# A change to a kernel

A Trainium2 kernel in raw Bass. Each change is traced through the code before it is run; then its result is given, and at the end why.

## The inputs

From the reference program:

~~~python
D_MODEL = 1024
BATCH = 1
SEQ = 2048
DEPTH = 1
DEC_BATCH = 1
DEC_SEQ = 512
PAST_LEN = 128
GRID_W = 64
ATT_HEADS = 8
ATT_HEAD_DIM = 64
D_ATT = ATT_HEADS * ATT_HEAD_DIM
WIN_ROWS = 8
WIN_COLS = 16
SSM_HEADS = 8
SSM_HEAD_DIM = 64
D_SSM = SSM_HEADS * SSM_HEAD_DIM
SSM_GROUPS = 2
D_STATE = 128
D_CONV = 5
CHUNK = 128
D_MIX = D_ATT + D_SSM
CONV_CH = D_SSM + 2 * SSM_GROUPS * D_STATE
D_IN_PROJ = 3 * D_ATT + D_SSM + CONV_CH + 2 * SSM_HEADS
D_FF = ((8 * D_MODEL + 3 * 256 - 1) // (3 * 256)) * 256
EPS = 1e-6
kernel_name = 'hymba_natten_ssd_encoder'
_drawn_inputs = setup_inputs
def setup_inputs(seed: int = 0) -> dict:
    key = jax.random.key(seed)
    ks = jax.random.split(key, 24)
    f32 = jnp.float32
    L = DEPTH
    def nrm(k, shape, scale):
        return jax.random.normal(k, shape, f32) * scale
    def gain(k, shape):
        return 1.0 + 0.05 * jax.random.normal(k, shape, f32)
    def dt_bias(k):
        u = jax.random.uniform(k, (L, SSM_HEADS), f32)
        dt = jnp.exp(u * (math.log(0.1) - math.log(0.001)) + math.log(0.001))
        return dt + jnp.log(-jnp.expm1(-dt))
    return {
        'x_prompt': jax.random.normal(ks[0], (BATCH, SEQ, D_MODEL), f32),
        'x_sample': jax.random.normal(ks[1], (DEC_BATCH, DEC_SEQ, D_MODEL), f32),
        'norm1_w': gain(ks[2], (L, D_MODEL)),
        'w_in': nrm(ks[3], (L, D_MODEL, D_IN_PROJ), D_MODEL ** -0.5),
        'q_norm_w': gain(ks[4], (L, ATT_HEAD_DIM)),
        'k_norm_w': gain(ks[5], (L, ATT_HEAD_DIM)),
        'rpb': nrm(ks[6], (L, ATT_HEADS, 2 * WIN_ROWS - 1, 2 * WIN_COLS - 1), 0.1),
        'conv_w': nrm(ks[7], (L, D_CONV, CONV_CH), D_CONV ** -0.5),
        'conv_b': nrm(ks[8], (L, CONV_CH), 0.01),
        'dt_bias_f': dt_bias(ks[9]),
        'dt_bias_b': dt_bias(ks[10]),
        'A_log_f': jnp.log(jax.random.uniform(ks[11], (L, SSM_HEADS), f32, 1.0, 16.0)),
        'A_log_b': jnp.log(jax.random.uniform(ks[12], (L, SSM_HEADS), f32, 1.0, 16.0)),
        'D_skip': gain(ks[13], (L, SSM_HEADS)),
        'ssm_norm_w': gain(ks[14], (L, D_SSM)),
        'w_out': nrm(ks[15], (L, D_MIX, D_MODEL), D_MIX ** -0.5),
        'norm2_w': gain(ks[16], (L, D_MODEL)),
        'w_gate': nrm(ks[17], (L, D_MODEL, D_FF), D_MODEL ** -0.5),
        'w_up': nrm(ks[18], (L, D_MODEL, D_FF), D_MODEL ** -0.5),
        'w_down': nrm(ks[19], (L, D_FF, D_MODEL), D_FF ** -0.5),
    }
def setup_inputs(seed=0):
    import zlib
    import numpy as np
    out = dict(_drawn_inputs(seed))
    spreads = {}
    factors = {'q_norm_w': 8.0, 'k_norm_w': 8.0, 'rpb': 6.425, 'conv_b': 6.035, 'D_skip': 6.128}
    for name, (base, spread) in spreads.items():
        noise = np.random.default_rng([zlib.crc32(name.encode()), seed]).standard_normal(out[name].shape)
        drawn = base * np.exp(spread * noise) if base else spread * noise
        out[name] = __import__('jax').numpy.asarray(drawn.astype(out[name].dtype))
    for name, factor in factors.items():
        out[name] = (out[name] * factor).astype(out[name].dtype)
    return out
~~~

## The kernel

This version passes the check below. Parts that the changes do not touch are left out, as marked.

~~~python
from contextlib import ExitStack, contextmanager
import concourse.bass as bass
from concourse import mybir
ALU = mybir.AluOpType
ACT = mybir.ActivationFunctionType
AX_X = mybir.AxisListType.X
F32 = mybir.dt.float32
F32R = mybir.dt.float32r
BF16 = mybir.dt.bfloat16
P = 128
D_MODEL = 1024
D_FF = 2816
TB = 512
SEQ, DEC_SEQ = 2048, 512
T = SEQ + DEC_SEQ
NTB = T // TB
KD = D_MODEL // P
KF = D_FF // P
TT = TB // P
HEADS = 8
HEAD = 64
# ... lines 22 to 31 left out
PR, PC = 4 + 2 * WIN_ROWS - 1 + 4, 16 + 2 * WIN_COLS - 1 + 16
# ... lines 33 to 36 left out
FP = KF // 2
PAIR_TILES = [(q, q + 4) for q in range(4)] + [(q + 4, q + 8) for q in range(4, 8)] + [(q + 8, q + 10) for q in (8, 9)]
# ... lines 39 to 43 left out
    def sem(name):
        held.append(nc.alloc_semaphore(prefix + name))
        return held[-1]
# ... lines 47 to 49 left out
def split_products(pe, out, w_hi, w_lo, x_hi, x_lo, first, last, resumed=False):
# ... lines 51 to 53 left out
def in_proj_phase(nc, x, w_in, cols, qk_w, bias_pad, copies, ident_dram, w_ffn, w_down, q_s, k_s, v_s, z_s, dtT, xbcT, xcT,
# ... lines 55 to 60 left out
    LAST = D_IN_PROJ - P
    KH = KD // 2
    KX = CONV_CH // P
    HALO = D_CONV // 2
    CB = 4
    LAST_CONVS = (3, 3, 2, 2, 3, 1, 2, 0)
    OPS = 7
    with ExitStack() as ctx:
        def sb(name, shape, dt=F32):
            return ctx.enter_context(nc.sbuf_tensor("i_" + name, shape, dt))
        sem = ctx.enter_context(phase_semaphores(nc, "i_"))
        def some(name, n):
            return [sem(f"{name}{i}") for i in range(n)]
        ident = sb("ident", [P, P])
        par_cols = sb("cols", [P, KD, 8])
# ... lines 76 to 166 left out
        def convs(tb, s, conv):
            if isinstance(tb, int) and tb == NTB - 1:
                both = [(tb - 1, j) for j in range(KX)] + [(tb, j) for j in range(KX)]
                behind = [sum(LAST_CONVS[:max(0, n - 4)]) for n in (s, s + 1)]
# ... lines 171 to 176 left out
        def _(sp):
# ... lines 178 to 183 left out
            def load_slot(tb, s):
# ... lines 185 to 187 left out
                if s < 4:
                    dst = raw[:, par].rearrange("p (k c) -> p k c", k=KD)
                    src = w_src[:, :, XBC0 + 2 * P * s:XBC0 + 2 * P * (s + 1)]
                else:
                    c0, k0 = COL[s - s % 2], KH * (s % 2)
                    dst = raw[:, par].rearrange("p (k c) -> p k c", k=KH)
                    src = w_src[:, k0:k0 + KH, c0:c0 + TB]
# ... lines 195 to 224 left out
            def store(tb, s, conv):
                if s < 4:
                    for ft in (2 * s, 2 * s + 1):
                        u, w = ft % 4, tb * USES + ft // 4
                        sp.wait_ge(ev_ready[u], w + 1)
                        sp.dma_start(xbcT[ft * P:(ft + 1) * P, bass.ds(xbc_col(tb), TB)], ev[:, u]) \
                          .then_inc(ev_stored[u], 16)
                if s == 3:
                    sp.wait_ge(dt_loaded, 32)
                    sp.wait_ge(dt_ev_ready, tb + 1)
                    sp.dma_start(dtT[:, bass.ds(tb * TB, TB)], dt_ev[P - 2 * HEADS:P]).then_inc(dt_stored, 16)
                if s % 2 and s > 4:
                    store_rows(tb, s, {5: z_s, 7: v_s, 9: q_s, 11: k_s}[s])
# ... lines 238 to 261 left out
        def _(act):
# ... lines 263 to 270 left out
            def x_squares(tb, u):
                act.wait_ge(x_loaded[u], 16 * (tb + 1))
                act.wait_ge(x_sq_done, TT * tb + u)
                act.activation(junk[:], x_t[:, u], ACT.Square, accum_out=x_ss[:, u:u + 1]).then_inc(x_sq_done, 1)
            def make_rstd(tb):
                act.preload_act_table_set(LOG_EXP)
                act.wait_ge(x_sq_done, TT * (tb + 1))
                act.activation(x_ln[:], x_ss[:], ACT.Ln, scale=1.0 / D_MODEL, bias=eps[:]).then_inc(x_ln_done, 1)
                act.wait_ge(x_ln_done, tb)
                act.wait_ge(xn_done, TT * tb)
                act.activation(x_rstd[:], x_ln[:], ACT.Exp, scale=-0.5).then_inc(x_rstd_done, 1)
            def first_rstd(u):
# ... lines 283 to 285 left out
                act.activation(junk[:], x_t[:, u], ACT.Square, accum_out=x_ss[:, col]).then_inc(x_sq_done, 1)
# ... lines 287 to 290 left out
                act.activation(x_rstd[:, col], x_ln[:, col], ACT.Exp, scale=-0.5).then_inc(first_rstd_done, 1)
            def h_high(tb, u):
                tok = slice(u * P, (u + 1) * P)
                act.wait_ge(h_f_done, TT * tb + u + 1)
                act.copy(h_hi[:, :, tok], h_f[:, :, tok]).then_inc(h_hi_done, 1)
# ... lines 296 to 312 left out
            def head_rstd(tb, s, u):
                m = tb * 2 + (s - 9) // 2
                act.wait_ge(ss_done[u], m + 1)
                act.activation(ss_ln[:, u], ss[:, u], ACT.Ln, scale=1.0 / HEAD, bias=eps[:]).then_inc(ln_done[u], 1)
                act.wait_ge(ln_done[u], m + 1)
                act.activation(rstd[:, u], ss_ln[:, u], ACT.Exp, scale=-0.5).then_inc(rstd_done[u], 1)
            def token_block(tb, more, conv):
                for s in range(SLOTS):
                    if s + 1 < SLOTS or more:
                        split_slot(tb, s + 1)
                    if s < 4:
                        for ft in (2 * s, 2 * s + 1):
# ... lines 325 to 327 left out
                            act.copy(ev[:, u], acc[:, u]).then_inc(ev_ready[u], 1)
                    if s == 3:
                        act.wait_ge(dt_ready, tb + 1)
                        act.wait_ge(dt_stored, 16 * tb)
                        act.copy(dt_ev[96:P], ps_dt[96:P]).then_inc(dt_ev_ready, 1)
# ... lines 333 to 373 left out
            act.copy(dt_hi[:], dt_raw[:]).then_inc(dt_hi_done, 1)
            blocks(act, token_block)
        @block.vector
        def _(dve):
# ... lines 378 to 382 left out
            def scale_x(tb, u):
# ... lines 384 to 387 left out
                dve.tensor_scalar(x_t[:, u], x_t[:, u], x_rstd[:, u:u + 1], None, ALU.mult).then_inc(xn_done, 1)
            def gain_h(tb, u):
                dve.wait_ge(h_turned, TT * tb + u + 1)
                dve.wait_ge(h_lo_done, TT * tb)
                dve.tensor_tensor(h_f[:, :, u * P:(u + 1) * P], turn_bank(tb, u),
                                  par_cols[:, :, 0:1].broadcast_to([P, KD, P]), ALU.mult).then_inc(h_f_done, 1)
# ... lines 394 to 475 left out
        def _(pool):
# ... lines 477 to 499 left out
            def make_ops(n):
                buf = n % 2
                pool.wait_ge(ops_loaded[buf], 32 * (n // 2 + 1))
                first, second, third, fourth = (ops[:, buf, q] for q in range(4, 8))
                if n < 2 * FP:
                    a21, a11, a12, a22 = (ops[:, buf, q] for q in range(4))
                    pool.tensor_tensor(first, a21, a22, ALU.add).then_inc(ops_made, 1)
                    pool.tensor_tensor(third, a11, a21, ALU.subtract).then_inc(ops_made, 1)
                    pool.wait_ge(ops_made, 4 * n + 1)
                    pool.tensor_tensor(second, first, a11, ALU.subtract).then_inc(ops_made, 1)
                    pool.wait_ge(ops_made, 4 * n + 3)
                    pool.tensor_tensor(fourth, a12, second, ALU.subtract).then_inc(ops_made, 1)
                else:
                    b11, b12, b21, b22 = (ops[:, buf, q] for q in range(4))
                    pool.tensor_tensor(first, b12, b11, ALU.subtract).then_inc(ops_made, 1)
                    pool.tensor_tensor(third, b22, b12, ALU.subtract).then_inc(ops_made, 1)
                    pool.wait_ge(ops_made, 4 * n + 1)
                    pool.tensor_tensor(second, b22, first, ALU.subtract).then_inc(ops_made, 1)
# ... lines 518 to 520 left out
                dst = w_ops[n // 2, n % 2] if n < 2 * FP else wd_ops[n - 2 * FP]
                pool.dma_start(dst, ops[:, buf, 4:8]).then_inc(ops_stored[buf], 16)
# ... lines 523 to 552 left out
        def _(pe):
# ... lines 554 to 562 left out
            def token_block(tb, more, conv):
                pe.wait_ge(h_lo_done, TT * (tb + 1))
                for s in range(SLOTS):
                    par = s % 2
                    pe.wait_ge(slot_lo_done[par], tb * (SLOTS // 2) + s // 2 + 1)
                    if s < 4:
                        hi = w_hi[:, par].rearrange("p (k c) -> p k c", k=KD)
                        lo = w_lo[:, par].rearrange("p (k c) -> p k c", k=KD)
                        for half in range(2):
# ... lines 572 to 574 left out
                            for k in range(KD):
                                last = split_products(pe, acc[:, u], hi[:, k, c], lo[:, k, c], h_hi[:, k], h_lo[:, k],
# ... lines 577 to 585 left out
                    if s >= 4:
                        kh = s % 2
                        hi = w_hi[:, par].rearrange("p (k c) -> p k c", k=KH)
                        lo = w_lo[:, par].rearrange("p (k c) -> p k c", k=KH)
                        for u in range(TT):
                            tok = slice(u * P, (u + 1) * P)
                            if kh == 0:
                                pe.wait_ge(ev_ready[u], tb * USES + USE[s])
                            for k in range(KH):
                                last = split_products(pe, acc[:, u], h_hi[:, kh * KH + k, tok], h_lo[:, kh * KH + k, tok],
                                                      hi[:, k], lo[:, k], kh + k == 0, kh * KH + k == KD - 1)
# ... lines 597 to 608 left out
def attention_phase(nc, q_s, k_s, v_s, copies, masks, ident_dram, mixT):
    NT = 20
    COLT = 4
    BANDS = NT // COLT
    NTOK = T // P
    FIRST = [0, 1, 3, 5, 8]
    COUNT = [3, 4, 4, 3, 2]
    BIAS_ROW = [4, 0, 0, 0, 4]
    COL = [0, 8, 24, 32]
# ... lines 618 to 624 stand in the diff
    BR, BC = 16, 48
    with ExitStack() as ctx:
        def sb(name, shape, dt=F32):
            return ctx.enter_context(nc.sbuf_tensor("a_" + name, shape, dt))
        sem = ctx.enter_context(phase_semaphores(nc, "a_"))
        def some(name, n):
            return [sem(f"{name}{i}") for i in range(n)]
        ident = sb("ident", [P, P])
        qa = [sb(f"qa{i}", [P, T], F32R) for i in range(2)]
        qb = [sb(f"qb{i}", [P, T], F32R) for i in range(2)]
        ka = [sb(f"ka{i}", [P, T], F32R) for i in range(2)]
        kb = [sb(f"kb{i}", [P, T], F32R) for i in range(2)]
        v = sb("v", [P, 2, COLT * KG, HEAD])
        q_raw = sb("q_raw", [P, 2, NTOK, 2, HEAD])
        k_raw = sb("k_raw", [P, 2, NTOK, 2, HEAD])
        bias = sb("bias", [P, 2, BR, BC])
        prob = sb("prob", [P, 4, TB])
# ... lines 642 to 655 stand in the diff
        first_loaded = some("first_loaded", BANDS)
        v_loaded = some("v_loaded", 2)
        bias_loaded = some("bias_loaded", 2)
        qa_high = sem("qa_high")
        q_turned = sem("q_turned")
        k_turned = sem("k_turned")
        qa_out = sem("qa_out")
        qb_out = sem("qb_out")
        ka_out = sem("ka_out")
        kb_out = sem("kb_out")
        scored = sem("scored")
        score_seen = sem("score_seen")
        topped = sem("topped")
# ... lines 669 to 679 stand in the diff
                eng.wait_ge(s, n)
        def pairs(eng, body):
            body(0, True, False)
            with eng.Fori(1, HEADS // 2 - 1) as i:
                body(i, False, False)
            body(HEADS // 2 - 1, False, True)
        def number(head):
# ... lines 687 to 692 stand in the diff
            if a >= lag:
                return head, a - lag
            if first and head[1] == 0:
                return None
            return ((head[0], 0) if head[1] == 1 else (head[0] - 1, 1)), a - lag + NT
        block = ctx.enter_context(nc.Block())
        @block.sync
        def _(sp):
# ... lines 701 to 704 left out
            def load_qk(head):
                d = bass.ds(number(head) * HEAD, HEAD)
# ... lines 707 to 709 left out
            def load_bias(head):
                for i in range(8):
                    at = bass.ds(number(head) * (PR * PC) + (7 - i) * PC, BR * PC)
                    src = skewed[:, at].rearrange("j (r c) -> j r c", c=PC)[:, :, 0:BC]
                    sp.dma_start(bias[16 * i:16 * i + 16, head[1]], src).then_inc(bias_loaded[head[1]], 16)
            def load_v(head):
                d = bass.ds(number(head) * HEAD, HEAD)
                for c in range(COLT):
                    for r in range(4):
                        sp.dma_start(v[32 * r:32 * r + 32, head[1], c * KG:(c + 1) * KG],
                                     v_src[r, COL[c]:COL[c] + 32, :, d]).then_inc(v_loaded[head[1]], 16)
            for g in range(BANDS):
                t = slice(g * TT, (g + 1) * TT)
                for twin in range(2):
                    sp.dma_start(q_raw[:, 0, t, twin], q_src[:, t, 0:HEAD]).then_inc(first_loaded[g], 16)
                    sp.dma_start(k_raw[:, 0, t, twin], k_src[:, t, 0:HEAD]).then_inc(first_loaded[g], 16)
                if g == 0:
                    sp.dma_start(ident[:], ident_dram).then_inc(const_loaded, 16)
# ... lines 728 to 732 left out
            with sp.Fori(0, HEADS // 2 - 1) as i:
                for par in range(2):
                    head = (i, par)
                    sp.wait_ge(q_turned, BANDS * (number(head) + 1))
                    sp.wait_ge(k_turned, BANDS * (number(head) + 1))
                    load_qk((i + 1, par))
                    sp.wait_ge(topped, NT * (number(head) + 1))
                    load_bias((i + 1, par))
                    sp.wait_ge(weighed, NT * (number(head) + 1))
# ... lines 742 to 765 stand in the diff
        def _(dve):
            def out_q_low(head, g):
                n, cols, low = BANDS * number(head) + g, slice(g * TB, (g + 1) * TB), slice(HEAD, 2 * HEAD)
                dve.wait_ge(q_turned, n + 1)
                dve.wait_ge(qa_high, n + 1)
                side = qa[head[1]][low, cols].rearrange("p (t i j) -> p t i j", t=COLT, i=8)
                dve.tensor_tensor(side, by_tile(ps_q[low]), side.bitcast(F32), ALU.subtract).then_inc(qa_out, 1)
            def out_k_low(head, g):
                n, cols = BANDS * number(head) + g, slice(g * TB, (g + 1) * TB)
                wait(dve, scored, NT * (number(head) - 1))
                dve.wait_ge(ka_out, n + 1)
                dve.tensor_tensor(kb[head[1]][0:HEAD, cols], ps_k[0:HEAD].rearrange("p t c -> p (t c)"),
                                  ka[head[1]][0:HEAD, cols].bitcast(F32), ALU.subtract).then_inc(kb_out, 1)
            def add_bias(head, a):
                G, b, c = NT * number(head) + a, a // COLT, a % COLT
                rows = COUNT[b] * 4
                n = COUNT[b] * P
                if a == 0:
                    dve.wait_ge(bias_loaded[head[1]], 16 * 8 * (head[0] + 1))
                dve.wait_ge(scored, G + 1)
                wait(dve, p_turned, G - 3)
                dve.sem_inc(score_seen, 1)
                dve.tensor_tensor_reduce(
                    prob[:, a % 4, 0:n].rearrange("p (r c) -> p r c", c=32),
                    ps_s[a % 2][:, 0:n].rearrange("p (r c) -> p r c", c=32),
                    bias[:, head[1], BIAS_ROW[b]:BIAS_ROW[b] + rows, BIAS_COL[c]:BIAS_COL[c] + 32],
                    1.0, LOWEST, ALU.add, ALU.max, top[:, a % 4:a % 4 + 1]).then_inc(topped, 1)
            def negate(head, a):
                G = NT * number(head) + a
# ... lines 795 to 817 stand in the diff
                    ahead = not (last and par == 1)
# ... lines 819 to 844 stand in the diff
                n, cols = BANDS * number(head) + g, slice(g * TB, (g + 1) * TB)
                wait(act, scored, NT * (number(head) - 1))
# ... lines 847 to 874 stand in the diff
                for par in range(2):
                    head = (i, par)
                    ahead = not (last and par == 1)
                    at = FIRST_GROUP_AT if first and par == 0 else GROUP_AT
                    for a in range(NT):
                        late = behind(head, a, LAG_TURN, first)
                        if late:
                            out_p(*late)
                        exp(head, a)
                        if ahead and a - 3 in at:
# ... lines 885 to 898 stand in the diff
                out_p(end, a)
            store(end, BANDS - 2)
            store(end, BANDS - 1)
        @block.tensor
        def _(pe):
            def turn_q(head, g):
                n = BANDS * number(head) + g
                if isinstance(head[0], int) and head == (0, 0):
                    pe.wait_ge(first_loaded[g], 64)
                elif g == 0:
                    pe.wait_ge(qk_loaded[head[1]], 64 * (head[0] + head[1]))
                wait(pe, qa_out, n)
                for t in range(TT):
                    last = pe.transpose(ps_q[:, t], q_raw[:, head[1], g * TT + t].rearrange("p s d -> p (s d)"), ident[:])
                last.then_inc(q_turned, 1)
            def turn_k(head, g):
                n = BANDS * number(head) + g
                wait(pe, ka_out, n)
                wait(pe, kb_out, n)
                for t in range(TT):
                    last = pe.transpose(ps_k[:, t], k_raw[:, head[1], g * TT + t].rearrange("p s d -> p (s d)"), ident[:])
                last.then_inc(k_turned, 1)
            def scores(head, a):
                G, b, c, par = NT * number(head) + a, a // COLT, a % COLT, head[1]
                if a == 0:
                    pe.wait_ge(masks_set[par], 32)
                    for s in (qa_out, qb_out, ka_out, kb_out):
                        pe.wait_ge(s, BANDS * (number(head) + 1))
                wait(pe, topped, G - 1)
                rows = slice(4 * FIRST[b], 4 * (FIRST[b] + COUNT[b]))
                cols = slice(COL[c], COL[c] + 32)
                def queries(x, k):
                    return x[par][0:k, a * P:(a + 1) * P]
                def keys(x, k):
                    return x[par][0:k].rearrange("p (r c) -> p r c", c=GRID_W)[:, rows, cols]
                out = ps_s[a % 2][:, 0:COUNT[b] * P].rearrange("p (r c) -> p r c", c=32)
                pe.matmul(out, queries(qa, P), keys(ka, P), start=True, stop=False)
                pe.matmul(out, queries(qb, MASK0 + MASKS), keys(kb, MASK0 + MASKS), start=False, stop=True) \
# ... lines 937 to 943 stand in the diff
                last.then_inc(p_turned, 1)
            def weigh(head, a):
                G, b, c, par = NT * number(head) + a, a // COLT, a % COLT, head[1]
# ... lines 947 to 958 stand in the diff
                    ahead = not (last and par == 1)
# ... lines 960 to 971 stand in the diff
                            turn_k(following(head), at[a - 3])
            pe.wait_ge(const_loaded, 16)
            for g in range(BANDS):
                turn_q((0, 0), g)
                turn_k((0, 0), g)
# ... lines 977 to 985 stand in the diff
    LAST, FIRST = SEQ // P - 1, SEQ // P
    H2 = 2 * HEADS
    SMALLEST = 1.2e-38
    GH = HEADS // GROUPS
    GW = GH * HEAD
    A_, NB, E_, DT, CD, W_ = (H2 * i for i in range(6))
    KX, KB = D_SSM // P, GROUPS
    with ExitStack() as ctx:
        def sb(name, shape, dt=F32):
            return ctx.enter_context(nc.sbuf_tensor("s_" + name, shape, dt))
        sem = ctx.enter_context(phase_semaphores(nc, "s_"))
        def two(name):
            return [sem(name + "0"), sem(name + "1")]
        ident = sb("ident", [P, P])
# ... lines 1000 to 1012 left out
        def heads(x):
            return x.rearrange("p (h d) -> p h d", d=HEAD)
        def by_head(x, n=HEAD):
            return x.unsqueeze(2).broadcast_to([P, x.shape[1], n])
# ... lines 1017 to 1019 left out
        with ExitStack() as ctx1:
            def sb1(name, shape, dt=F32):
                return ctx1.enter_context(nc.sbuf_tensor("s1_" + name, shape, dt))
            def ps1(name, shape):
                return ctx1.enter_context(nc.psum_tensor("s1_" + name, shape, F32))
# ... lines 1025 to 1078 left out
            def at(c):
# ... lines 1080 to 1084 left out
            with nc.Block() as block:
                @block.sync
                def _(sp):
                    sp.dma_start(ident[:], ident_dram).then_inc(const_loaded, 16)
# ... lines 1089 to 1094 left out
                    src = xcT.rearrange("(k p) t -> p k t", p=P)
# ... lines 1096 to 1110 left out
                def _(dve):
# ... lines 1112 to 1146 left out
                    pf, px, total = sums(ps_x[0]), sums(ps_x[1]), sums(ps_b[0])
# ... lines 1148 to 1169 left out
                    def weigh_x(i, par, c):
                        dve.wait_ge(cut_done[par], i)
                        dve.tensor_copy(tab_c[:, par:par + 1], tab[:, at(c), CD:CD + 2 * H2]).then_inc(tab_out[par], 1)
# ... lines 1173 to 1187 left out
                def _(act):
# ... lines 1189 to 1200 left out
                    def out_x(i, par, c):
                        act.wait_ge(x_turned[par], i + 1)
                        act.copy(flat(x_tok[:, at(c)]), ps_x[par][:].rearrange("p k c -> p (k c)")).then_inc(x_out[par], 1)
                        act.wait_ge(s_ready[par], i)
                        act.copy(b_tok[:, par], ps_b[par][:, 0:KB].rearrange("p k c -> p (k c)")).then_inc(b_out[par], 1)
                        act.copy(sums_bf[0:H2, bass.ds(c * P, P)], ps_b[par][0:H2, KB]).then_inc(sum_high_done[par], 1)
                    def out_s(i, par, c):
                        act.wait_ge(sum_rest_done[par], i + 1)
                        act.copy(sum_mid[:, bass.ds(c * P, P)], sum_rest[:, par]).then_inc(sum_mid_done[par], 1)
                        act.wait_ge(s_ready[par], i + 1)
                        act.copy(flat(s_f[:, at(c)]), ps_s[par][0][:]).then_inc(s_out[par], 1)
                    ahead(act, out_x, out_s)
                @block.gpsimd
                def _(pool):
# ... lines 1215 to 1222 left out
                    def next_a(i, par, c):
                        if not isinstance(i, int) or i > 0:
                            pool.wait_ge(x_turned[par], i)
                        pool.tensor_copy(a_now[:, par].unsqueeze(2), a_f_b[:, :, at(c)]).then_inc(a_ready[par], 1)
                    next_a(0, 0, NCH - 1)
                    pool.wait_ge(tables_made, 1)
                    def pair(i, last):
                        c = NCH - 1 - 2 * i if last else pool.snap(NCH - 1 - 2 * i)
                        for par in range(2):
# ... lines 1232 to 1238 left out
                            pool.tensor_tensor(heads(h_cut[:, par]), heads(flat(h_b[:, at(c - par + 1)])),
                                               by_head(tab_c[:, par, HEADS:H2]), ALU.mult).then_inc(cut_done[par], 1)
# ... lines 1241 to 1284 left out
        with ExitStack() as ctx2:
            def sb2(name, shape, dt=F32):
                return ctx2.enter_context(nc.sbuf_tensor("s2_" + name, shape, dt))
            def ps2(name, shape):
                return ctx2.enter_context(nc.psum_tensor("s2_" + name, shape, F32))
# ... lines 1290 to 1309 left out
            ps_t = ps2("ps_t", [P, KX, P])
# ... lines 1311 to 1319 left out
            t_out = sem("t_out")
# ... lines 1321 to 1354 left out
            with nc.Block() as block:
                @block.sync
                def _(sp):
                    src = xcT.rearrange("(k p) t -> p k t", p=P)
                    dst = mixT.rearrange("(k p) t -> p k t", p=P)
# ... lines 1360 to 1368 left out
                    def store(i, par):
                        sp.wait_ge(t_out, chunk(i, par) + 1)
                        sp.dma_start(dst[:, K0:, bass.ds(chunk(i, par) * P, P)], gT[:, par]).then_inc(g_stored[par], 16)
# ... lines 1372 to 1467 left out
                def _(act):
                    def decays(i, par, quarters):
                        c = chunk(i, par)
                        act.wait_ge(y_ready[par], i)
                        for q in quarters:
# ... lines 1473 to 1482 left out
                            for h in range(GH):
                                at = NB + d * HEADS + g * GH + h
# ... lines 1485 to 1487 left out
                    def group_rstd(i, par):
                        act.wait_ge(gated[par], i + 1)
                        for g in range(GROUPS):
                            act.activation(junk[:, par, g], g_t[:, par, g * GW:(g + 1) * GW], ACT.Square,
                                           accum_out=ss[:, par, g:g + 1]).then_inc(sq_done[par], 1)
# ... lines 1493 to 1580 left out
def out_proj_phase(nc, mixT, w_out, x, norm_w, ident_dram, x1, h_ops):
    PAIRS = T // P // 2
    BANKS = D_MODEL // TB
    KH = KD // 2
    with ExitStack() as ctx:
        def sb(name, shape, dt=F32):
            return ctx.enter_context(nc.sbuf_tensor("o_" + name, shape, dt))
        sem = ctx.enter_context(phase_semaphores(nc, "o_"))
        def two(name):
            return [sem(name + "0"), sem(name + "1")]
        ident = sb("ident", [P, P])
# ... lines 1592 to 1690 left out
        def _(dve):
# ... lines 1692 to 1702 left out
            def scale(i, par):
                dve.wait_ge(rstd_done[par], i + 1)
                dve.wait_ge(turned[par], i)
                dve.tensor_scalar(xn[:, par], x1_t[:, par], rstd[:, par:par + 1], None, ALU.mult) \
                   .then_inc(xn_done[par], 1)
# ... lines 1708 to 1797 left out
def ffn_up_phase(nc, h_ops, w_ffn, w_ops, hid_ops):
    KH = KD // 2
    SLOTS = 7
    RING = 2 * SLOTS
# ... lines 1802 to 1804 left out
    NB = 448
    BANK = (0, 1, 2, 3, 0, 2, 3)
    QUARTER = {0: 1, 4: 2, 5: 3}
    SUM = {1: 1, 2: 2, 3: 0, 6: 3}
    C11, C12, C21, C22 = range(4)
    with ExitStack() as ctx:
        def sb(name, shape, dt=F32):
            return ctx.enter_context(nc.sbuf_tensor("u_" + name, shape, dt))
        sem = ctx.enter_context(phase_semaphores(nc, "u_"))
        def some(name, n):
            return [sem(f"{name}{i}") for i in range(n)]
# ... lines 1816 to 1847 left out
        def wait(eng, s, n):
            if not isinstance(n, int) or n > 0:
                eng.wait_ge(s, n)
        def pairs(eng, body):
            for b in range(3):
                if b == 0:
                    body(b, 0, False, False)
                lo = 1 if b == 0 else 0
# ... lines 1856 to 1867 left out
        def _(sp):
            def load_w(g, n):
                i, j, mat = g % FP, n // 2, n % 2
                if j in QUARTER:
                    src = w_ffn[i, mat, :, QUARTER[j]].rearrange("p k c -> p (k c)")
                else:
                    src = w_ops[i, mat, :, SUM[j]]
# ... lines 1875 to 1879 left out
            def put(g, j, tile):
                b, i = g // FP, g % FP
                n = BLOCK_N[b]
                return sp.dma_start(hid_ops[j, i, :, BLOCK_AT[b]:BLOCK_AT[b] + n], tile[:, 0:n])
# ... lines 1884 to 1900 left out
            for g in range(3 * FP):
                end = g == 3 * FP - 1
# ... lines 1903 to 2066 left out
        def _(pe):
# ... lines 2068 to 2087 left out
            def pair(b, g, new_h, end):
                first = isinstance(g, int) and g == 0
# ... lines 2090 to 2092 left out
def ffn_down_phase(nc, hid_ops, w_down, wd_ops, x1, y):
    SLOTS = 7
    RING = 10
    BLOCKS = ((0, 4), (4, 3), (7, 3))
    WHOLE = {0: (0, 0), 2: (1, 0), 6: (1, 1)}
    SUM = {1: 1, 3: 2, 4: 0, 5: 3}
    BANKS = (0, 1, 0, 1, 0, 1, 0)
    OUT = {2: (0, 0), 4: (1, 1), 5: (1, 0), 6: (0, 1)}
# ... lines 2101 to 2103 left out
    with ExitStack() as ctx:
        def sb(name, shape, dt=F32):
            return ctx.enter_context(nc.sbuf_tensor("d_" + name, shape, dt))
        sem = ctx.enter_context(phase_semaphores(nc, "d_"))
        def some(name, n):
            return [sem(f"{name}{i}") for i in range(n)]
        raw = sb("raw", [P, RING, 2 * TB])
        hi = sb("hi", [P, RING, 2 * TB], F32R)
        lo = sb("lo", [P, RING, 2 * TB], F32R)
# ... lines 2113 to 2141 left out
        def following(n):
            return [(b, j) for b in range(len(BLOCKS)) for j in range(SLOTS)
                    if n == min((b * SLOTS + j + 1) * FP + AFTER - 1, len(STEPS) - 1)]
# ... lines 2145 to 2166 left out
            def store(b, j):
                e = turn(b, j)
                sp.wait_ge(y_made, e + 1)
                for t, r in enumerate(rows(b, j)):
                    sp.dma_start(y[r, out_cols(j)], y_t[:, e % 2, t]).then_inc(y_stored[e % 2], 16)
# ... lines 2172 to 2322 left out
    cols = np.zeros((P, KD, 8), np.float32)
# ... lines 2324 to 2335 left out
        cols=cols, qk_rows=np.broadcast_to(qk, (P,) + qk.shape), head_rows=np.broadcast_to(heads, (P,) + heads.shape),
        ssm_gain=by_partition(np, weights["ssm_norm_w"], D_SSM // P), norm2=by_partition(np, weights["norm2_w"], KD),
        ident=np.eye(P, dtype=np.float32), ident_bf=np.eye(P).astype(mybir.dt.np(BF16)),
# ... lines 2339 to 2349 left out
~~~

## The check

Each version is built for the chip and then run in the instruction-level simulator with its race detector on. The run must end, and the outputs must be finite and agree with the reference within bounds. A version can fail by a data race, a semaphore race, a deadlock, NaN or inf, wrong values, a read of memory that it has not written, or a refusal by the build. The simulator fills memory that was never written with NaN and refuses most reads of bytes that still belong to an earlier tile.

## Change 1, to the kernel above

~~~diff
--- before.py
+++ after.py
@@ -618,7 +618,7 @@
     BIAS_COL = [16, 8, 8, 0]
     ROWS = T // GRID_W
     KG = ROWS // 4
-    LAG_TURN, LAG_PV = 2, 3
+    LAG_TURN, LAG_PV, LAG_OUT, LAG_MIX, LAG_PUT, LAG_STORE = 2, 3, 4, 6, 7, 8
     GROUP_AT = {0: 0, 4: 1, 7: 2, 10: 3, 13: 4}
     FIRST_GROUP_AT = {3 * g + 1: g for g in range(BANDS)}
     MASK0, MASKS = HEAD, 48
@@ -642,14 +642,16 @@
         probT = sb("probT", [P, 2, TT, P])
         top = sb("top", [P, 4])
         neg_top = sb("neg_top", [P, 4])
-        total = sb("total", [P, 4])
-        inv = sb("inv", [P, 4])
+        total = sb("total", [P, 2, COLT])
+        inv = sb("inv", [P, 2, COLT])
+        o_tok = sb("o_tok", [P, NT, 2, HEAD])
         outT = sb("outT", [P, T])
         ps_s = [ctx.enter_context(nc.psum_tensor(f"a_ps_s{i}", [P, TB], F32)) for i in range(2)]
         ps_p = [ctx.enter_context(nc.psum_tensor(f"a_ps_p{i}", [P, TT, P], F32)) for i in range(2)]
         ps_q = ctx.enter_context(nc.psum_tensor("a_ps_q", [P, TT, P], F32))
         ps_k = ctx.enter_context(nc.psum_tensor("a_ps_k", [P, TT, P], F32))
-        ps_o = ctx.enter_context(nc.psum_tensor("a_ps_o", [P, COLT, P], F32))
+        ps_o = ctx.enter_context(nc.psum_tensor("a_ps_o", [P, 2, COLT, HEAD], F32))
+        ps_t = ctx.enter_context(nc.psum_tensor("a_ps_t", [P, COLT, P], F32))
         const_loaded = sem("const_loaded")
         masks_set = some("masks_set", 2)
         qk_loaded = some("qk_loaded", 2)
@@ -669,11 +671,12 @@
         biased = sem("biased")
         exped = sem("exped")
         inverted = sem("inverted")
-        scaled = some("scaled", 2)
         p_turned = sem("p_turned")
         p_out = sem("p_out")
         weighed = sem("weighed")
         o_out = sem("o_out")
+        o_turned = sem("o_turned")
+        t_out = sem("t_out")
         o_stored = some("o_stored", BANDS)
         def wait(eng, s, n):
             if not isinstance(n, int) or n > 0:
@@ -687,6 +690,11 @@
             return 2 * head[0] + head[1]
         def following(head):
             return (head[0], 1) if head[1] == 0 else (head[0] + 1, 0)
+        def band_slot(head, b):
+            return (head[1] + b) % 2
+        def band_behind(head, a, lag, first):
+            late = behind(head, a, lag, first)
+            return (late[0], late[1] // COLT) if late and late[1] % COLT == COLT - 1 else None
         def by_tile(bank):
             return bank.rearrange("p t c -> p (t c)").rearrange("p (i t j) -> p t i j", i=8, t=COLT)
         def behind(head, a, lag, first):
@@ -742,24 +750,24 @@
                     load_v((i + 1, par))
         @block.gpsimd
         def _(pool):
-            def scale(head, a):
-                G, n = NT * number(head) + a, COUNT[a // COLT] * P
-                pool.wait_ge(inverted, G + 1)
-                pool.tensor_tensor(prob[:, a % 4, 0:n], prob[:, a % 4, 0:n],
-                                   inv[:, a % 4:a % 4 + 1].broadcast_to([P, n]), ALU.mult).then_inc(scaled[1], 1)
+            def twin_q_high(head, g):
+                n, cols = BANDS * number(head) + g, slice(g * TB, (g + 1) * TB)
+                wait(pool, scored, NT * (number(head) - 1))
+                pool.wait_ge(qa_high, n + 1)
+                high = qa[head[1]][0:HEAD, cols].bitcast(F32)
+                pool.tensor_tensor(qb[head[1]][0:HEAD, cols], high, high, ALU.max).then_inc(qb_out, 1)
             def pair(i, first, last):
                 for par in range(2):
-                    head = (i, par)
-                    for a in range(NT):
-                        late = behind(head, a, 1, first)
-                        if late and late[1] % 2 == 1:
-                            scale(*late)
+                    if not (last and par == 1):
+                        for g in range(BANDS):
+                            twin_q_high(following((i, par)), g)
             for i in range(2):
                 for side, which in ((qb[i], 0), (kb[i], 1)):
                     pool.dma_start(side[MASK0:MASK0 + MASKS], masks[:, which].bitcast(F32R)) \
                         .then_inc(masks_set[i], 16)
+            for g in range(BANDS):
+                twin_q_high((0, 0), g)
             pairs(pool, pair)
-            scale((HEADS // 2 - 1, 1), NT - 1)
             for b in range(BANDS):
                 pool.wait_ge(o_stored[b], 16 * HEADS // 2)
         @block.vector
@@ -795,23 +803,22 @@
                 dve.wait_ge(topped, G + 1)
                 dve.tensor_scalar(neg_top[:, a % 4:a % 4 + 1], top[:, a % 4:a % 4 + 1], -1.0, None, ALU.mult) \
                    .then_inc(biased, 1)
-            def invert(head, a):
-                G = NT * number(head) + a
-                dve.wait_ge(exped, G + 1)
-                dve.reciprocal(inv[:, a % 4:a % 4 + 1], total[:, a % 4:a % 4 + 1]).then_inc(inverted, 1)
-            def scale(head, a):
-                G, n = NT * number(head) + a, COUNT[a // COLT] * P
-                dve.wait_ge(inverted, G + 1)
-                dve.tensor_scalar(prob[:, a % 4, 0:n], prob[:, a % 4, 0:n], inv[:, a % 4:a % 4 + 1], None, ALU.mult) \
-                   .then_inc(scaled[0], 1)
+            def invert(head, b):
+                B, s = BANDS * number(head) + b, band_slot(head, b)
+                dve.wait_ge(exped, COLT * (B + 1))
+                dve.reciprocal(inv[:, s], total[:, s]).then_inc(inverted, 1)
             def out_band(head, b):
-                lo = HEAD * head[1]
-                dve.wait_ge(weighed, NT * number(head) + COLT * (b + 1))
-                if head[1] == 0:
-                    wait(dve, o_stored[b], 16 * head[0])
-                dst = outT[lo:lo + HEAD, b * TB:(b + 1) * TB].rearrange("p (i t j) -> p t i j", i=8, t=COLT)
-                src = ps_o[lo:lo + HEAD].rearrange("p t (i j) -> p t i j", i=8)
-                dve.tensor_copy(dst, src).then_inc(o_out, 1)
+                B, s = BANDS * number(head) + b, band_slot(head, b)
+                dve.wait_ge(weighed, COLT * (B + 1))
+                dve.wait_ge(inverted, B + 1)
+                wait(dve, o_turned, BANDS * head[0] + b + 1 - BANDS)
+                dve.tensor_tensor(o_tok[:, COLT * b:COLT * (b + 1), head[1]], ps_o[:, s],
+                                  inv[:, s].unsqueeze(2).broadcast_to([P, COLT, HEAD]), ALU.mult).then_inc(o_out, 1)
+            def put(i, b):
+                dve.wait_ge(o_turned, BANDS * i + b + 1)
+                wait(dve, o_stored[b], 16 * i)
+                dst = outT[:, b * TB:(b + 1) * TB].rearrange("p (i t j) -> p t i j", i=8, t=COLT)
+                dve.tensor_copy(dst, ps_t[:].rearrange("p t (i j) -> p t i j", i=8)).then_inc(t_out, 1)
             def pair(i, first, last):
                 for par in range(2):
                     head = (i, par)
@@ -819,26 +826,27 @@
                     at = FIRST_GROUP_AT if first and par == 0 else GROUP_AT
                     for a in range(NT):
                         add_bias(head, a)
-                        late = behind(head, a, 1, first)
-                        if late:
-                            invert(*late)
                         negate(head, a)
-                        if late and late[1] % 2 == 0:
-                            scale(*late)
                         if ahead and a - 4 in at:
                             out_q_low(following(head), at[a - 4])
                         if ahead and a - 5 in at:
                             out_k_low(following(head), at[a - 5])
-                        late = behind(head, a, LAG_PV, first)
-                        if late and late[1] % COLT == COLT - 1:
-                            out_band(late[0], late[1] // COLT)
+                        late = band_behind(head, a, LAG_OUT, first)
+                        if late:
+                            invert(*late)
+                            out_band(*late)
+                        late = band_behind(head, a, LAG_PUT, first)
+                        if late and late[0][1] == 1:
+                            put(late[0][0], late[1])
             for g in range(BANDS):
                 out_q_low((0, 0), g)
                 out_k_low((0, 0), g)
             pairs(dve, pair)
             end = (HEADS // 2 - 1, 1)
-            invert(end, NT - 1)
+            put(end[0], BANDS - 2)
+            invert(end, BANDS - 1)
             out_band(end, BANDS - 1)
+            put(end[0], BANDS - 1)
         @block.scalar
         def _(act):
             def out_q_high(head, g):
@@ -847,28 +855,25 @@
                 act.wait_ge(q_turned, n + 1)
                 act.copy(qa[head[1]][:, cols].rearrange("p (t i j) -> p t i j", t=COLT, i=8), by_tile(ps_q[:])) \
                    .then_inc(qa_high, 1)
-            def twin_q_high(head, g):
-                n, cols = BANDS * number(head) + g, slice(g * TB, (g + 1) * TB)
-                act.wait_ge(qa_high, n + 1)
-                act.copy(qb[head[1]][0:HEAD, cols], qa[head[1]][0:HEAD, cols].bitcast(F32)).then_inc(qb_out, 1)
             def out_k(head, g):
                 n, cols = BANDS * number(head) + g, slice(g * TB, (g + 1) * TB)
                 wait(act, scored, NT * (number(head) - 1))
                 act.wait_ge(k_turned, n + 1)
                 act.copy(ka[head[1]][:, cols], ps_k[:].rearrange("p t c -> p (t c)")).then_inc(ka_out, 1)
             def exp(head, a):
-                G, n = NT * number(head) + a, COUNT[a // COLT] * P
+                G, n, s, c = NT * number(head) + a, COUNT[a // COLT] * P, band_slot(head, a // COLT), a % COLT
                 act.wait_ge(biased, G + 1)
-                wait(act, inverted, G - 3)
+                if c == 0:
+                    wait(act, inverted, BANDS * number(head) + a // COLT - 1)
                 act.activation(prob[:, a % 4, 0:n], prob[:, a % 4, 0:n], ACT.Exp, bias=neg_top[:, a % 4:a % 4 + 1],
-                               accum_out=total[:, a % 4:a % 4 + 1]).then_inc(exped, 1)
+                               accum_out=total[:, s, c:c + 1]).then_inc(exped, 1)
             def out_p(head, a):
                 G, n = NT * number(head) + a, COUNT[a // COLT]
                 act.wait_ge(p_turned, G + 1)
                 wait(act, weighed, G - 1)
                 act.copy(probT[:, a % 2, 0:n], ps_p[a % 2][:, 0:n]).then_inc(p_out, 1)
             def store(head, b):
-                act.wait_ge(o_out, BANDS * number(head) + b + 1)
+                act.wait_ge(t_out, BANDS * head[0] + b + 1)
                 act.dma_start(mixT[bass.ds(head[0] * P, P), b * TB:(b + 1) * TB], outT[:, b * TB:(b + 1) * TB]) \
                    .then_inc(o_stored[b], 16)
             def pair(i, first, last):
@@ -885,14 +890,12 @@
                             out_q_high(following(head), at[a - 3])
                         if ahead and a - 4 in at:
                             out_k(following(head), at[a - 4])
-                            twin_q_high(following(head), at[a - 4])
-                        late = behind(head, a, LAG_PV + 2, first)
-                        if late and late[0][1] == 1 and late[1] % COLT == COLT - 1:
-                            store(late[0], late[1] // COLT)
+                        late = band_behind(head, a, LAG_STORE, first)
+                        if late and late[0][1] == 1:
+                            store(*late)
             for g in range(BANDS):
                 out_q_high((0, 0), g)
                 out_k((0, 0), g)
-                twin_q_high((0, 0), g)
             pairs(act, pair)
             end = (HEADS // 2 - 1, 1)
             for a in range(NT - LAG_TURN, NT):
@@ -937,7 +940,7 @@
                   .then_inc(scored, 1)
             def turn_p(head, a):
                 G = NT * number(head) + a
-                pe.wait_ge(scaled[a % 2], (NT // 2) * number(head) + a // 2 + 1)
+                pe.wait_ge(exped, G + 1)
                 wait(pe, p_out, G - 1)
                 for j in range(COUNT[a // COLT]):
                     last = pe.transpose(ps_p[a % 2][:, j], prob[:, a % 4, j * P:(j + 1) * P], ident[:])
@@ -947,12 +950,18 @@
                 if a == 0:
                     pe.wait_ge(v_loaded[par], 16 * 16 * (head[0] + 1))
                 if c == 0:
-                    wait(pe, o_out, BANDS * number(head) + b)
+                    wait(pe, o_out, BANDS * number(head) + b - 1)
                 pe.wait_ge(p_out, G + 1)
                 for j in range(COUNT[b]):
-                    last = pe.matmul(ps_o[HEAD * par:HEAD * (par + 1), c], v[:, par, c * KG + FIRST[b] + j],
-                                     probT[:, a % 2, j], start=j == 0, stop=j == COUNT[b] - 1)
+                    last = pe.matmul(ps_o[:, band_slot(head, b), c], probT[:, a % 2, j],
+                                     v[:, par, c * KG + FIRST[b] + j], start=j == 0, stop=j == COUNT[b] - 1)
                 last.then_inc(weighed, 1)
+            def turn_o(i, b):
+                pe.wait_ge(o_out, BANDS * (2 * i + 1) + b + 1)
+                wait(pe, t_out, BANDS * i + b)
+                for t in range(COLT):
+                    last = pe.transpose(ps_t[:, t], o_tok[:, COLT * b + t].rearrange("p s d -> p (s d)"), ident[:])
+                last.then_inc(o_turned, 1)
             def pair(i, first, last):
                 for par in range(2):
                     head = (i, par)
@@ -960,12 +969,15 @@
                     at = FIRST_GROUP_AT if first and par == 0 else GROUP_AT
                     for a in range(NT):
                         scores(head, a)
+                        late = behind(head, a, LAG_TURN, first)
+                        if late:
+                            turn_p(*late)
                         late = behind(head, a, LAG_PV, first)
                         if late:
                             weigh(*late)
-                        late = behind(head, a, LAG_TURN, first)
-                        if late:
-                            turn_p(*late)
+                        late = band_behind(head, a, LAG_MIX, first)
+                        if late and late[0][1] == 1:
+                            turn_o(late[0][0], late[1])
                         if ahead and a - 2 in at:
                             turn_q(following(head), at[a - 2])
                         if ahead and a - 3 in at:
@@ -977,9 +989,11 @@
             pairs(pe, pair)
             end = (HEADS // 2 - 1, 1)
             weigh(end, NT - LAG_PV)
+            turn_o(end[0], BANDS - 2)
             for a in range(NT - LAG_TURN, NT):
                 turn_p(end, a)
                 weigh(end, a)
+            turn_o(end[0], BANDS - 1)
 def ssd_phase(nc, xcT, dtT, z_s, head_rows, norm_cols, tri, tri_masks, pick, ident_dram, ident_bf_dram, mixT):
     NCH = T // P
     PAIRS = NCH // 2
~~~

### Trace

1. The diff in order.
 - Lags become 2, 3, 4, 6, 7, 8.
 - `total` and `inv` become [P, 2, COLT]; `o_tok` [P, 20, 2, 64] is new in SBUF.
 - `ps_o` becomes [P, 2, COLT, HEAD]; `ps_t` is a new PSUM tensor.
 - `scaled` (two semaphores) goes; `o_turned` and `t_out` come.
 - `band_slot` and `band_behind` are added.
 - Pool drops `scale` and takes `twin_q_high`, writing `qb` and incrementing `qb_out`.
 - Vector: `invert` per band, `out_band` into `o_tok`, `put` into `outT`.
 - Scalar: `exp` accumulates into `total[:, s, c:c + 1]`; `store` waits on `t_out`.
 - Tensor: `turn_p` waits on `exped`, `weigh` swaps operands, `turn_o` is new, and `turn_p` now precedes `weigh`.

2. Space. `ps_s` 2 banks, `ps_p` 2, `ps_q` 1, `ps_k` 1; `ps_o` holds 2·4·64 = 512 fp32, 2048 B, exactly one bank; `ps_t` one. The sum is 8. In SBUF the growth is 20·2·64·4 = 10240 B. The eight q/k arrays take 81920, `v`, `q_raw`, `k_raw` 61440, and `bias`, `prob`, `probT`, `outT`, `o_tok`, `ident` 39424. About 183 KB stands against 208 KiB, which closes it. The semaphore count is unchanged.

3. Operands. `weigh` now has stationary `probT[:, a % 2, j]` (keys × queries) and moving `v` (keys × 64), giving [128 queries, 64]. `out_band` takes one PSUM input and one SBUF input; `inv[:, s].unsqueeze(2)` is [P, 4, 1] broadcast to [P, 4, 64]. Dividing after the weighted sum gives the same value, because the divisor belongs to the query row. `twin_q_high` touches SBUF only, so Pool may run it, and max(high, high) is a copy. Legal and numerically right.

4. Does the Pool copy race with `qa` or `qb`? It waits `qa_high` ≥ n + 1, so the high half is written. It waits `scored` ≥ 20·(number − 1), so the scores of head number − 2, which used the same `qb`, are finished. The next overwrite of `qa` waits `scored` through this head, and `scores` itself waits `qb_out` ≥ 5·(number + 1). Mask DMAs write partitions 64–111, the copy 0–63; `out_q_low` writes `qa` 64–127. Closed by those lines.

5. Slots of `total` and `inv`. B = 5·(2h + par) + b has parity (par + b), equal to `band_slot`. For B = 2, `exp` at c = 0 waits `inverted` ≥ 1, so band 0 of that slot has been read. `invert` waits `exped` ≥ 4(B + 1), and `out_band` waits `inverted` ≥ B + 1, as the Trainium skill's VectorE page demands for a same-engine read after write. `invert` of B follows `out_band` of B − 2: inside the loop the intervening `add_bias` waits on `p_turned`, and tensor program order puts the needed `turn_p` behind `weigh(4B)`, which waited for `o_out` ≥ B − 1; for the last band the `put` before it waits on `o_turned`, behind a `turn_o` that waited for `o_out`. No fault here.

6. `prob` after removal of `scale`. `turn_p` waits `exped` ≥ G + 1. `add_bias` overwrites slot a % 4 after `p_turned` ≥ G − 3, so the transpose of G − 4 has ended, and with it that tile's `exp`, reader of `neg_top`. The removed `inverted` wait in `exp` guarded only `total`, now handled per band.

7. Deadlock. Take band 0, last tile t = 3. `weigh(3)` is at tensor step 6; `out_band` at vector step 7, `turn_o` (for par 1) at tensor step 9, `put` at vector step 10, `store` at scalar step 11. Each waits on an earlier step of another queue. `turn_p(a − 2)` before `weigh(a − 3)` works: `p_out` of a − 3 comes from scalar step a − 1, which needs `weighed` of a − 5. At the tail the loop reaches `turn_o` band 2 (tile 11, a = 17). After it come `weigh(17)`, `turn_o(3)`, tiles 18 and 19, then `turn_o(4)`; vector does `put(3)`, band 4's `invert`, `out_band`, `put(4)`; scalar stores 3 and 4. Every count is met, and Pool's 16·8//2 = 64 equals four stores of 16.

8. `o_tok`, `ps_t`, `outT`. `out_band` waits `o_turned` ≥ 5·h + b − 4, so the previous pair's band b has been read. `turn_o` waits `o_out` ≥ 5·(2i + 1) + b + 1, covering both twins, and `t_out` ≥ 5i + b, so `ps_t` has been drained. `put` waits `o_turned` ≥ 5i + b + 1 and `o_stored[b]` ≥ 16i. These orderings hold.

9. `ps_o`. The old wait was `wait(pe, o_out, BANDS * number(head) + b)`: all earlier bands copied out before the next wrote. The new one is `wait(pe, o_out, BANDS * number(head) + b - 1)`, one band looser. Question: does band B writing one slot meet the vector engine reading band B − 1 in the other? Both slots are in one tensor of 2048 B, so they share the one bank. Bytes are disjoint (slot 0: 0–1023, slot 1: 1024–2047), but both engines use all 128 partitions, hence all four quadrants.

10. Run band 1 of head (0, 0). Tensor step 7: `scores(7)`, `turn_p(5)`, then `weigh(4)`, with c = 0 and target 5·0 + 1 − 1 = 0, so `wait` emits nothing. It still needs `p_out` ≥ 5, from scalar step 6. Vector step 7: `add_bias(7)` waits `scored` ≥ 8, then `negate(7)`, `invert(0)`, and `out_band(0)` reads `ps_o[:, 0]` after `weighed` ≥ 4. `weigh(4)` to `weigh(7)` write `ps_o[:, 1]`. Does another chain order them? `weigh(4)` depends on `exp(4)` and `out_p(4)`, none behind `out_band(0)`. `out_band(0)` needs only four finished `weigh` calls, not `weigh(4)`. Both become ready around `scores(7)`, so overlap is natural. For a middle band, B = 7, the target is 6, meaning bands 0–5 are read; band 6's read is still free against band 7's writes. The pattern repeats until the last band.

11. The Trainium skill's PSUM page says TensorE writing and VectorE reading the same bank × quadrant collide even at disjoint columns, the hardware does not arbitrate, and the guard must be by bank, not address. No printed semaphore supplies that guard. The clearing effect of `start` is a separate matter: each c group finishes before the next starts, so cleared bits spoil no open sum and the finished data stays.

12. Ranking. Values, counts, space and progress all hold. The one fault is the split bank in steps 9–11: unordered tensor writes and vector reads of `ps_o` from the first band change on. The forecast is a data race of the PSUM-bank kind; the remaining doubt is whether the detector judges by bank or only by bytes, since the bytes themselves are disjoint.

Verdict before the run: it fails with a data race (chance of passing: 30 in 100).

### Result

The version was refused by the build.

~~~text
AssertionError: tensor_tensor on nc.gpsimd: max with in0 dt.float32, in1 dt.float32 and out dt.float32r has no Pool-engine datapath: with a floating-point out the Pool engine runs only pow, or add, subtract and mult on floating-point inputs (neuron-cc: NCC_IBIR766 "the Pool engine only supports pow/add/subtract/mult for float TensorTensor", or NCC_IXCG966 / NCC_IXCG083 when in0 is a 32- or 64-bit integer); use nc.vector.tensor_tensor
  line 2299, in build: attention_phase(nc, q_s, k_s, v_s, copies, masks, ident, mixT)
  line 751, in attention_phase: @block.gpsimd
  line 769, in _: twin_q_high((0, 0), g)
  line 758, in twin_q_high: pool.tensor_tensor(qb[head[1]][0:HEAD, cols], high, high, ALU.max).then_inc(qb_out, 1)
~~~

## Trying a fix

The build refuses an opcode, before any order of events matters. `twin_q_high((0, 0), g)`, called at line 769, reaches the `pool.tensor_tensor` of line 758 with `ALU.max`, two float32 inputs and a float32r output. For a floating-point output the message leaves the Pool engine only pow, add, subtract and mult. Change 1 moved this copy from `act.copy` to Pool and wrote it as max(high, high); step 3 of the trace checked the memory and the value, but not the operation. To stay on Pool, the repair has to move the same 64 rows there and keep the `qb_out` increment. One input is enough, so `pool.tensor_copy`, which `next_a` already uses, fits better than a `tensor_tensor` add or mult, which would need a constant tile. The other printed Pool `tensor_tensor` calls use add, subtract or mult.

~~~diff
--- before.py
+++ after.py
@@ -756,5 +756,5 @@
                 pool.wait_ge(qa_high, n + 1)
                 high = qa[head[1]][0:HEAD, cols].bitcast(F32)
-                pool.tensor_tensor(qb[head[1]][0:HEAD, cols], high, high, ALU.max).then_inc(qb_out, 1)
+                pool.tensor_copy(qb[head[1]][0:HEAD, cols], high).then_inc(qb_out, 1)
             def pair(i, first, last):
                 for par in range(2):
~~~

The copy carries no ALU operation, so the quoted refusal has nothing left to match; waits, bytes and counts stay. A float32 to float32r copy on Pool is not shown elsewhere in the printed lines, and the build could still object to it. The larger doubt is the fault that the refusal may hide: steps 9 to 11 leave tensor writes and vector reads of the one `ps_o` bank unordered, and a detector that judges by bank would report them. Chance of passing: 57 in 100.

The patched version failed with a data race.

~~~text
PsumBankConflict: PSUM bank conflict (core 0): DVE READ(a_ps_o) and the earlier PE WRITE(a_ps_o) both use PSUM bank 6, partitions 0-31, and nothing orders them: the earlier instruction is PE instruction #3264 and engine DVE is only synchronized with PE instructions through #3256. Two engines may not access one 2048-byte PSUM bank within the same 32-partition quadrant at the same time, reads included and whether or not their bytes overlap (here partitions 0-127 on PE and 0-127 on DVE): the bank is one single-ported RAM per partition and the hardware does not arbitrate. On trn2 the NEFF runs to completion and NRT reports TRAINIUM_NC_ERROR_TYPE_PSUM_COLLISION (NRT_EXEC_COMPLETED_WITH_ERR, code 1004), a colliding read can return corrupted data and a colliding Activation or DVE write is mostly dropped; measured for every pairing of a PE write, an Activation read or write and a DVE read or write in one block, clean across quadrants and across banks. Order the two with a semaphore wait, or put them on different banks. (neuron-cc's scheduler fences such pairs, in a pass concourse does not ru
~~~

### A second try, on top of the first

The first cause was right and its patch closed it: the build now ends, and the bank race of steps 9 to 11, hidden until then, shows. `out_band` reads `ps_o[:, s]` on DVE while PE writes the other slot; both slots are 2 * COLT * HEAD fp32, one 2048-byte bank, on all partitions. The message names bank 6, PE instruction #3264 and synchronization only through #3256; its end is cut. Change 1 loosened the wait of `weigh` to `o_out` of 5 * number + b - 1, so band B starts once band B - 2 has been read. The last band must be read too: the target has to be 5 * number + b. In the other direction `weighed` already orders the read. With the other PSUM tensors kept as they are, separate banks would need a ninth bank beside the eight in use, so the wait is the simpler place.

~~~diff
--- before.py
+++ after.py
@@ -951,5 +951,5 @@
                     pe.wait_ge(v_loaded[par], 16 * 16 * (head[0] + 1))
                 if c == 0:
-                    wait(pe, o_out, BANDS * number(head) + b - 1)
+                    wait(pe, o_out, BANDS * number(head) + b)
                 pe.wait_ge(p_out, G + 1)
                 for j in range(COUNT[b]):
~~~

Each band's first matmul now follows the vector read of every earlier band, so the bank has one user at a time. The new risk is deadlock: for band 1, `weigh(4)` stands at tensor step 7 behind `scores(7)` and `turn_p(5)`, and `out_band(0)` at vector step 7 needs only `scores(7)` and earlier work. Across heads, step 3 works alike. `ps_t` and the other printed PSUM tensors have full waits; left-out lines keep some doubt. Chance of passing: 88 in 100.

The patched version passed the check.

The run confirms both patches together: the build accepts the Pool copy, and the detector finds no unordered access to the `ps_o` bank; it was not run on a chip. The wait cures the race, and tensor writes no longer overlap the vector read of the other slot.

## Why change 1 failed

Two rules decide the case. The build's message gives the first: in a `tensor_tensor` with a floating-point out, the operations that the Pool engine runs do not include max. Until the change the scalar engine made this twin with `act.copy`, and Pool's `scale` used `ALU.mult`.

The Trainium skill's PSUM page gives the second: two engines are kept apart by bank and quadrant, not by address. The old wait on every earlier band did that.

On a chip. The build refuses this version, so no program exists and nothing reaches a chip.

The trace in hindsight. Step 3 went wrong: "`twin_q_high` touches SBUF only, so Pool may run it, and max(high, high) is a copy." It tested the memory and the value, and took the operation for granted. The trace cites no source for the floating-point operations of Pool. The printed code gave a warning: the removed `scale` used `ALU.mult`, and in the printed lines `ALU.max` was the only new operation on that engine.

Step 12's "The one fault is the split bank in steps 9–11" is false, because the operation of step 3 was a fault too and was met first. Steps 9 to 11 were right about the other one: once the build went through, the run reported the bank that the two slots of `ps_o` share. It also settled the doubt of step 12, since the detector judges by bank and not only by bytes. The patched version keeps both slots in that bank and orders their use.

Step 2's "In SBUF the growth is 20·2·64·4 = 10240 B" leaves out `total` and `inv`, which grow by 16 B each. The space still suffices, and the slip played no part in either failure.

To carry over. When a change moves a floating-point elementwise operation to the Pool engine, check the ALU operation itself against what that engine runs (by this message pow, add, subtract and mult for `tensor_tensor`), besides its memory and its waits. When a change splits one PSUM bank into slots that share a 32-partition quadrant, keep the waits that order the two engines over the whole bank in that quadrant.
